# A change to a kernel

A Trainium2 kernel in raw Bass. Each change is traced through the code before it is run; then its result is given, and at the end why.

## The inputs

From the reference program:

~~~python
D_MODEL = 1024
BATCH = 1
SEQ = 1024
DEPTH = 1
D_MIX = D_MODEL
D_SGU = D_MIX // 2
SGU_GROUPS = 4
SGU_GROUP_DIM = D_SGU // SGU_GROUPS
CHUNK = 128
N_HEADS = 8
HEAD_DIM = (D_MIX - D_SGU) // N_HEADS
N_KV_HEADS = 2
GQA_GROUP = N_HEADS // N_KV_HEADS
ROT_DIM = HEAD_DIM // 4
ROPE_THETA = 500000.0
IDX_HEADS = 8
IDX_DIM = 64
TOPK_MAX = 256
Q_BLOCK = 128
D_FF = 4 * D_MODEL
EPS = 1e-6
COL_SIZES = (D_SGU, D_SGU,
             N_HEADS * HEAD_DIM,
             N_KV_HEADS * HEAD_DIM,
             N_KV_HEADS * HEAD_DIM,
             IDX_HEADS * IDX_DIM,
             IDX_DIM,
             IDX_HEADS)
D_IN = sum(COL_SIZES)
_first_inputs = first_inputs
_narrow_inputs = first_inputs
RWKV_WIDTH = D_MODEL // 2
RWKV_HEAD = 64
RWKV_HEADS = RWKV_WIDTH // RWKV_HEAD
DECAY_LORA = 64
AAA_LORA = 64
GATE_LORA = 128
LNX_EPS = 64e-5
DECAY_SCALE = math.exp(-0.5)
SSM_WIDTH = D_MODEL // 2
SSM_GROUP = 16
SSM_GROUPS = SSM_WIDTH // SSM_GROUP
SSM_STATE = 64
def setup_inputs(seed=0):
    out = dict(first_inputs(seed))
    for name, value in second_inputs(seed + 1).items():
        if name != "x":
            out[name + "_2"] = value
    return out
def setup_inputs(seed=0):
    import zlib
    import numpy as np
    out = dict(_drawn_inputs(seed))
    spreads = {}
    factors = {}
    for name, (base, spread) in spreads.items():
        noise = np.random.default_rng([zlib.crc32(name.encode()), seed]).standard_normal(out[name].shape)
        drawn = base * np.exp(spread * noise) if base else spread * noise
        out[name] = __import__('jax').numpy.asarray(drawn.astype(out[name].dtype))
    for name, factor in factors.items():
        out[name] = (out[name] * factor).astype(out[name].dtype)
    return out
~~~

## The kernel

This version passes the check below. Parts that the changes do not touch are left out, as marked.

~~~python
from contextlib import ExitStack
import numpy as np
import concourse.bass as bass
from concourse import mybir
P = 128
S = 1024
D = 1024
HALF = 512
KT = D // P
NT = S // P
D_SGU = 512
HEADS = 8
HD = 64
# ... lines 14 to 18 left out
CH = 64
# ... lines 20 to 61 left out
        self.sem = ctx.enter_context(nc.semaphore(name))
        self.n = 0
class Core:
    def __init__(self, nc, ctx, dram):
        self.nc, self.ctx, self.dram = nc, ctx, dram
        self.names = {}
        self.ring_order, self.ring_turn = [], 0
        self.psum = ctx.enter_context(nc.psum_tensor("psum", [P, 8, HALF], F32))
# ... lines 70 to 96 left out
    def sbuf(self, ctx, name, shape, dt=F32):
        n = self.names[name] = self.names.get(name, 0) + 1
        return ctx.enter_context(self.nc.sbuf_tensor(name if n == 1 else f"{name}_{n}", shape, dt))
    def turn_of_ring(self):
        turn, self.ring_turn = self.ring_turn, self.ring_turn + 1
        return 0 < turn < len(self.ring_order), (self.ring_order + [None])[min(turn + 1, len(self.ring_order))]
    def pair(self, ctx, name, shape):
        return [self.sbuf(ctx, name + part, shape, F32R)[:] for part in ("_high", "_low")]
    def flag(self, name):
        return Signal(self.nc, self.ctx, name)
# ... lines 107 to 109 left out
    def const(self, name):
        at, n = CONST_AT[name]
        return self.consts[:, at:at + n]
class Chain:
    def __init__(self, eng, of):
        self.eng, self.of, self.n = eng, of, of.n
    def step(self, ins):
        ins.then_inc(self.of.sem, 1)
        self.n += 1
        return self.n
    def wait(self, n=None):
        self.eng.wait_ge(self.of.sem, self.n if n is None else n)
# ... lines 122 to 138 left out
    K.setup.n = 32
def split(dve, chain, x, high, low):
    sem, value = chain
# ... lines 142 to 155 left out
def dense(nc, K, weights, n_tiles, kg, kt, rhs, width, step, on="scalar", post=None, parts=None, to_split=None,
# ... lines 157 to 165 left out
    total = n_tiles * kg
    psum = K.psum
    ahead, after = K.turn_of_ring()
# ... lines 169 to 171 left out
    def over_tiles(eng, tile, peel=0):
# ... lines 173 to 178 left out
    with ExitStack() as ctx:
# ... lines 180 to 184 left out
        def _(sp):
# ... lines 186 to 194 left out
            for to, of in side or []:
                sp.dma_start(to, of).then_inc(K.load_done.sem, 16)
# ... lines 197 to 201 left out
        def _(pe):
            def tile(i, j):
                pe.wait_ge(K.acc_free.sem, i * un + (accfree0 + j + 1))
                for g in range(kg):
# ... lines 206 to 212 left out
                    for k in range(kt):
# ... lines 214 to 217 left out
                        if parts:
                            high, low = tiles_of(parts[0]), tiles_of(parts[1])
# ... lines 220 to 228 left out
        def drain(eng):
            def tile(i, j):
                if post:
                    eng.wait_ge(K.posted.sem, i * un + (post0 + j + 1))
                eng.wait_ge(K.slab_used.sem, i * per + (used0 + RING + (j + 1) * kg))
                eng.wait_ge(K.setup.sem, 32)
                step(eng, acc(j), i * un + j, j % 2).then_inc(K.acc_free.sem, 1)
# ... lines 236 to 281 left out
def ada(nc, K, side):
    CHUNKS = 6
    with ExitStack() as ctx:
        act_c = K.sbuf(ctx, "silu_c", [P, KT])
        part = K.sbuf(ctx, "mod_parts", [P, 2, D])
# ... lines 287 to 290 left out
        _, after = K.turn_of_ring()
        with nc.Block() as block:
# ... lines 293 to 303 left out
            def _(dve):
                dve.wait_ge(K.act_done.sem, act0 + 1)
                with dve.Fori(0, loops) as i:
                    for s in range(per):
# ... lines 308 to 314 left out
                        w, to = K.ring[:, s % RING, :], part[:, c, :]
                        if k == 0:
                            ins = dve.tensor_scalar(to, w, act_c[:, 0:1], None, op0=ALU.mult)
                        else:
                            ins = dve.scalar_tensor_tensor(out=to, in0=w, scalar=act_c[:, k:k + 1], in1=to,
# ... lines 320 to 347 left out
        with nc.Block() as block:
            @block.vector
            def _(dve):
# ... lines 351 to 355 left out
                for at, gain in ((16, "g_post_mix"), (40, "g_post_ffn")):
                    ins = dve.tensor_tensor(out=K.mod[:, at:at + 8], in0=K.mod[:, at:at + 8],
# ... lines 358 to 360 left out
def rms_norm(nc, K, ctx, src, tiles, out, gain, bias=None, add=None, size=None, eps="eps",
             side=None, store=None):
    size = size or tiles * P
    with ExitStack() as ctx:
        sq = K.sbuf(ctx, "squares", [P, 2, S])
        odd = K.sbuf(ctx, "odd_squares", [P, S])
        root = K.sbuf(ctx, "root", [P, S])
        pairs = tiles // 2
# ... lines 369 to 371 left out
        with nc.Block() as block:
            if side or store is not None:
                @block.sync
                def _(sp):
# ... lines 376 to 379 left out
                    if store is not None:
                        for t in range(tiles):
                            sp.wait_ge(K.scaled.sem, scaled0 + t + 1)
                            sp.dma_start(store[:, t, :], out[:, t, :]).then_inc(K.store_done.sem, 16)
# ... lines 384 to 386 left out
            def _(act):
# ... lines 388 to 391 left out
                act.wait_ge(K.sq_used.sem, used0 + pairs)
# ... lines 393 to 409 left out
            def _(dve):
                for p in range(pairs):
# ... lines 412 to 414 left out
                    dve.tensor_tensor(out=odd[:], in0=x, in1=x, op=ALU.mult).then_inc(K.odd_ready.sem, 1)
# ... lines 416 to 420 left out
                dve.reciprocal(root[:], root[:]).then_inc(K.scale_ready.sem, 1)
                dve.wait_ge(K.scale_ready.sem, scale0 + 1)
                for t in range(tiles):
                    to = src if add is not None else out
# ... lines 425 to 443 left out
def move(nc, K, pairs):
    with nc.Block() as block:
        @block.sync
        def _(sp):
            for to, of in pairs:
                sp.dma_start(to, of).then_inc(K.load_done.sem, 16)
# ... lines 450 to 460 left out
    c(dve.tensor_scalar(turns, turns, MAGIC, None, op0=ALU.add))
# ... lines 462 to 468 left out
def rope(nc, K, x, tiles, cos, sin):
    with ExitStack() as ctx:
        turned = K.sbuf(ctx, "turned", [P, 2, S])
# ... lines 472 to 502 left out
def rope_values(nc, K, h, wa, val, w_idx, cos, sin):
    ready0, free0 = K.pe_done.n, K.dve_done.n
    with ExitStack() as ctx:
        pos_i = K.sbuf(ctx, "positions_int", [P, S], I32)
        angle = K.sbuf(ctx, "angle", [P, S])
        turns = K.sbuf(ctx, "turns", [P, S])
        load0, act0 = K.load_done.n, K.act_done.n
        values_copied = K.flag("values_copied").sem
        at = {}
        with nc.Block() as block:
            @block.sync
            def _(sp):
                sp.dma_start(pos_i[:], K.dram["positions"].broadcast_to([P, S])).then_inc(K.load_done.sem, 16)
# ... lines 516 to 556 left out
SCORED = [7, 4, 2, 6, 5, 3]
def index_scores(nc, K, rot, w_idx, score, bits):
    QI, KI, BANKS, RELUS = 5, 9, 4, 3
    steps = [(b, h) for b in SCORED for h in range(HEADS)]
    with ExitStack() as ctx:
        relu = K.sbuf(ctx, "relu_scores", [P, RELUS, S])
        scores_ready, relu_done, score_added, causal_done = (
            K.flag(n).sem for n in ("scores_ready", "relu_done", "score_added", "causal_done"))
        psum = K.psum
# ... lines 566 to 569 left out
        with nc.Block() as block:
            @block.tensor
            def _(pe):
                for i, (b, h) in enumerate(steps):
                    if i >= BANKS:
                        pe.wait_ge(relu_done, i - BANKS + 1)
                    rows, n = slice((h % 2) * HD, (h % 2 + 1) * HD), (b + 1) * P
# ... lines 577 to 592 left out
            def _(dve):
                for i, (b, h) in enumerate(steps):
# ... lines 595 to 599 left out
                    else:
                        dve.wait_ge(score_added, i)
                        ins = dve.scalar_tensor_tensor(out=s, in0=relu[:, i % RELUS, 0:n], scalar=w, in1=s,
# ... lines 603 to 605 left out
            def _(pool):
# ... lines 607 to 615 left out
                for a, b in enumerate(SCORED):
                    pool.wait_ge(score_added, HEADS * (a + 1))
# ... lines 618 to 620 left out
def select_and_gate(nc, K, parts, zu, zv, score, bits, rot):
    high, low = parts
    PER, GROUP = 2, 3
    slabs = 2 * RING
    ahead, after = K.turn_of_ring()
    assert ahead
    with ExitStack() as ctx:
# ... lines 628 to 636 left out
        step = ints("step_bits", [P, 31, 2 * GROUP])
        w = K.sbuf(ctx, "w_spatial", [P, 4, P])
        bias = K.sbuf(ctx, "b_spatial", [P, 4, P])
# ... lines 640 to 645 left out
        (slab_high, slab_split, token_gelued, gate_gelued, squared, root_made, inverted, normed, mask_made, mix_ready,
         mix_biased) = (K.flag(n).sem for n in (
             "gate_slab_high", "gate_slab_split", "token_gelued", "gate_gelued", "gate_squared", "gate_root",
             "gate_inverted", "gate_normed", "gate_mask_made", "mix_ready", "mix_biased"))
        with nc.Block() as block:
            @block.sync
            def _(sp):
                sp.dma_start(w[:], K.dram["w_spatial"]).then_inc(K.load_done.sem, 16)
                sp.dma_start(bias[:], K.dram["b_spatial"].broadcast_to([P, 4, P])).then_inc(K.load_done.sem, 16)
# ... lines 655 to 660 left out
            def _(pe):
# ... lines 662 to 684 left out
                pe.wait_ge(normed, NT)
# ... lines 686 to 693 left out
            def _(act):
                def split_high(s):
# ... lines 696 to 699 left out
                    act.activation(w_high[:, s % 2, :], K.ring[:, slot, :], ACT.Copy).then_inc(slab_high, 1)
# ... lines 701 to 704 left out
                def square(n):
# ... lines 706 to 708 left out
                    for g in range(4):
                        ins = act.activation(scrap[:, g * P:(g + 1) * P], zv[:, n, g * P:(g + 1) * P], ACT.Square,
                                             accum_out=ms[:, n, g:g + 1])
# ... lines 712 to 715 left out
                for n in range(NT):
# ... lines 717 to 722 left out
                for n in range(4, NT):
# ... lines 724 to 728 left out
                act.wait_ge(squared, NT)
                act.activation(ms[:], ms[:], ACT.Sqrt, scale=1.0 / P, bias=K.col("eps")).then_inc(root_made, 1)
                act.wait_ge(inverted, 1)
                for n in range(NT):
                    for g in range(4):
                        z = zv[:, n, g * P:(g + 1) * P]
                        ins = act.activation(z, z, ACT.Copy, scale=ms[:, n, g:g + 1])
                    ins.then_inc(normed, 1)
            @block.gpsimd
            def _(pool):
                pool.wait_ge(K.load_done.sem, load0 + 32)
                pool.tensor_tensor(out=w[:], in0=w[:], in1=K.const("t_ge_s").unsqueeze(1).broadcast_to([P, 4, P]),
                                   op=ALU.mult).then_inc(mask_made, 1)
                for m in range(8):
                    g, h = m // 2, m % 2
                    pool.wait_ge(mix_biased, m + 1)
                    pool.tensor_tensor(out=zu[:, g, h * HALF:(h + 1) * HALF], in0=mixed[:, m % 4, :],
                                       in1=zu[:, g, h * HALF:(h + 1) * HALF], op=ALU.mult).then_inc(K.pool_done.sem, 1)
            @block.vector
            def _(dve):
                c = Chain(dve, K.dve_done)
                cols = (slice(0, GROUP), slice(GROUP, 2 * GROUP))
# ... lines 751 to 755 left out
                def add_bias(m):
# ... lines 757 to 760 left out
                    dve.scalar_tensor_tensor(
                        out=mixed[:, m % 4, :].rearrange("p (n t) -> p n t", n=4),
                        in0=K.psum[:, m, :].rearrange("p (n t) -> p n t", n=4), scalar=K.col("g_sgu_v", g),
                        in1=bias[:, g:g + 1, :].broadcast_to([P, 4, P]), op0=ALU.mult, op1=ALU.add) \
                        .then_inc(mix_biased, 1)
                def keys(x, j):
                    b = SCORED[j]
                    return x[:, score_at(b):score_at(b + 1)]
                def count_above(j, at_least):
                    counted[j] = c.step(dve.tensor_scalar(keys(above, j), keys(score, j), at_least, None,
                                                          op0=ALU.is_ge, op1=ALU.add, accum_out=count[:, j:j + 1]))
# ... lines 772 to 774 left out
                def take_bit(g):
                    c.wait(counted[GROUP * g + GROUP - 1])
                    return c.step(dve.scalar_tensor_tensor(out=take[:, cols[g]], in0=count[:, cols[g]],
                                                           scalar=TOPK - 0.5, in1=below[:, cols[g]], op0=ALU.is_ge,
                                                           op1=ALU.not_equal))
                def add_bit(g, bit, taken):
                    c.wait(taken)
                    return c.step(dve.scalar_tensor_tensor(out=found[:, cols[g]], in0=take[:, cols[g]], scalar=bit,
                                                           in1=found[:, cols[g]], op0=ALU.logical_shift_left,
                                                           op1=ALU.bitwise_or))
                def next_test(g, bit, added):
                    c.wait(added)
                    tested[g] = c.step(dve.tensor_tensor(out=test[:, cols[g]], in0=found[:, cols[g]],
                                                         in1=step[:, bit, cols[g]], op=ALU.bitwise_or))
# ... lines 789 to 798 left out
                c(dve.tensor_tensor(out=step[:], in0=bits[:, 0, :].unsqueeze(2).broadcast_to(wide),
                                    in1=sign[:].unsqueeze(1).broadcast_to(wide), op=ALU.bitwise_and))
                c(dve.tensor_tensor(out=step[:], in0=step[:], in1=bits[:, 1, :].unsqueeze(2).broadcast_to(wide),
# ... lines 802 to 806 left out
                for bit in range(30, -1, -1):
# ... lines 808 to 810 left out
                    if i == 18:
                        dve.wait_ge(root_made, 1)
                        dve.reciprocal(ms[:], ms[:]).then_inc(inverted, 1)
# ... lines 814 to 818 left out
                        taken = take_bit(g)
                        if more:
                            count_test(other)
                        added = add_bit(g, bit, taken)
                        if more:
                            count_test(other + 1)
                        if bit:
                            next_test(g, bit - 1, added)
                        if more:
                            count_test(other + 2)
                c.wait()
                for j in range(2 * GROUP):
                    b = SCORED[j]
                    s, n = keys(score, j), (b + 1) * P
                    found_j = found[:, j:j + 1].bitcast(F32)
                    c.step(dve.tensor_scalar(keys(above, j), s, found_j, None, op0=ALU.is_gt, op1=ALU.add,
                                             accum_out=count[:, j:j + 1]))
                    equal_made = c.step(dve.tensor_scalar(equal[:, 0:n], s, found_j, None, op0=ALU.is_equal))
                    c.wait(equal_made - 1)
                    c.step(dve.tensor_scalar(need[:, j:j + 1], count[:, j:j + 1], -1.0, float(TOPK), op0=ALU.mult,
                                             op1=ALU.add))
                    c.wait(equal_made)
                    c(dve.tensor_tensor_scan(rank[:, 0:n], K.const("ones")[:, 0:1].broadcast_to([P, n]),
                                             equal[:, 0:n], 0.0, ALU.mult, ALU.add))
                    c(dve.scalar_tensor_tensor(out=equal[:, 0:n], in0=rank[:, 0:n], scalar=need[:, j:j + 1],
                                               in1=equal[:, 0:n], op0=ALU.is_le, op1=ALU.mult))
                    c(dve.scalar_tensor_tensor(out=s, in0=s, scalar=found_j, in1=equal[:, 0:n], op0=ALU.is_gt,
                                               op1=ALU.add))
                    c(dve.tensor_scalar(s, s, -NEVER, NEVER, op0=ALU.mult, op1=ALU.add))
                K.dve_done.n = c.n
    K.load_done.n += 32
    K.pool_done.n += 8
    K.slab_used.n += slabs
    for f in K.slab_loaded:
        f.n += 32
# ... lines 854 to 917 stand in the diff
                    for j in range(4):
# ... lines 919 to 935 stand in the diff
                def exponentials(i):
# ... lines 937 to 964 stand in the diff
                    b, u = steps[i]
# ... lines 966 to 996 stand in the diff
                    dve.wait_ge(root_made, a + 1)
                    dve.reciprocal(m, m).then_inc(inverted, 1)
                    dve.wait_ge(inverted, a + 1)
# ... lines 1000 to 1025 stand in the diff
        hidden = K.sbuf(ctx, "hidden", [P, FT, HALF])
        for half in range(S // HALF):
            at = half * HALF
            h_half = h[:, :, at:at + HALF]
            def square(dve, t, j):
                tile = hidden[:, bass.ds(t, 1), :]
                return dve.tensor_tensor(out=tile, in0=tile, in1=tile, op=ALU.mult)
            with ExitStack() as up:
                dense(nc, K, w_up, FT, 1, KT, None, HALF,
                      lambda eng, acc, t, j: eng.activation(hidden[:, bass.ds(t, 1), :], acc, ACT.Relu),
                      post=square, parts=K.pair(up, "h_half", [P, KT, HALF]), to_split=h_half)
            mlp_down(nc, K, hidden, w_down, h_half)
def mlp_down(nc, K, hidden, weights, out):
    PER, OUTS = 2, 4
    slabs = FT // PER
    total = slabs * (KT // OUTS)
    ahead, after = K.turn_of_ring()
    with ExitStack() as ctx:
        w_high = K.sbuf(ctx, "weight_high", [P, 2, PER * OUTS * P], F32R)
        w_low = K.sbuf(ctx, "weight_low", [P, 2, PER * OUTS * P], F32R)
        x_high = K.sbuf(ctx, "hidden_high", [P, 2, PER, HALF], F32R)
        x_low = K.sbuf(ctx, "hidden_low", [P, 2, PER, HALF], F32R)
        used0, high0, xhigh0, split0 = K.slab_used.n, K.slab_high.n, K.tile_high.n, K.slab_split.n
        loaded0 = [f.n for f in K.slab_loaded]
        def over_slabs(eng, per_slab):
            for g in range(KT // OUTS):
                with eng.Fori(0, slabs // RING) as i:
                    for s in range(RING):
                        per_slab(g, i, s)
        with nc.Block() as block:
            @block.sync
            def _(sp):
                if not ahead:
                    first_slabs(sp, K, weights, PER * OUTS * P)
                with sp.Fori(1, total // RING) as i:
                    for s in range(RING):
                        sp.wait_ge(K.slab_used.sem, i * RING + (used0 + s + 1))
                        sp.dma_start(K.ring[:, s, :], weights[i * RING + s]).then_inc(K.slab_loaded[s].sem, 16)
                prefetch(sp, K, after, used0, total)
# ... lines 1065 to 1077 left out
            def _(pe):
                def products(g, i, s, first, last):
                    pe.wait_ge(K.slab_split.sem, i * RING + (split0 + g * slabs + s + 1))
                    for kk in range(PER):
                        for t in range(OUTS):
                            at = slice((kk * OUTS + t) * P, (kk * OUTS + t + 1) * P)
                            for m, (w, x) in enumerate(((w_high, x_high), (w_high, x_low), (w_low, x_high))):
# ... lines 1085 to 1098 left out
            def _(act):
                for g in range(KT // OUTS):
                    act.wait_ge(K.slab_used.sem, used0 + RING + (g + 1) * slabs)
                    for t in range(g * OUTS, (g + 1) * OUTS):
                        act.activation(out[:, t, :], K.psum[:, t, :], ACT.Copy)
    K.slab_used.n += total
    K.slab_high.n += total
    K.slab_split.n += total
    K.tile_high.n += total
    for f in K.slab_loaded:
        f.n += 16 * total // RING
# ... lines 1110 to 1127 left out
def rwkv_features(nc, K, zm, gate, bonus, parts_dram, decay_dram):
    dram = K.dram
    with ExitStack() as ctx:
# ... lines 1131 to 1149 left out
        psum = K.psum
        def two(bank):
            return psum[:, bank:bank + 2, :].rearrange("p b f -> p (b f)")
        with nc.Block() as block:
            @block.sync
            def _(sp):
# ... lines 1156 to 1158 left out
                for j in range(WT):
# ... lines 1160 to 1165 left out
                    for half in range(2):
                        sp.dma_start(decay_dram[:, 2 * j + half, :], end[half * HD:(half + 1) * HD, j, :]) \
# ... lines 1168 to 1170 left out
            def _(pe):
                pe.wait_ge(K.load_done.sem, load0 + 32)
                pe.wait_ge(act_sem, act0 + 2)
                def lora(j):
                    cols = slice(j * P, (j + 1) * P)
                    if j:
                        pe.wait_ge(act_sem, drained(j - 1))
                    for h in range(2):
                        at = slice(h * HALF, (h + 1) * HALF)
# ... lines 1180 to 1184 left out
                def head_sums(x):
                    for h in range(2):
                        mm = pe.matmul(psum[:, 6 + h, :], K.const("head_ones"), x[:, h * HALF:(h + 1) * HALF],
# ... lines 1188 to 1271 left out
def shift_mix(nc, K, h, zm, side):
    with ExitStack() as ctx:
        one_less = K.sbuf(ctx, "one_less_mu", [P, SHIFT_TILES])
        before = K.sbuf(ctx, "z_before", [P, 2, S + 1])
# ... lines 1276 to 1284 left out
        def drain(eng, acc, t, j):
# ... lines 1286 to 1294 left out
def rwkv_chunks(nc, K, parts_dram, decay_dram, y):
    H = HEADS
    with ExitStack() as ctx:
        def buf(name, shape):
            return K.sbuf(ctx, name, list(shape))
        def signals(*names):
            return [K.flag(n).sem for n in names]
# ... lines 1302 to 1313 left out
        low = buf("a_low", (P, H, P))
# ... lines 1315 to 1326 left out
        psum = K.psum
# ... lines 1328 to 1342 left out
        with nc.Block() as block:
# ... lines 1344 to 1352 left out
            def _(pool):
                pool.wait_ge(K.load_done.sem, load0 + 32)
                def tile(i, s):
                    pool.wait_ge(m_made, count(i, s, 2, 1))
                    for c in range(2):
                        ins = pool.tensor_tensor(
# ... lines 1359 to 1363 left out
            def _(pe):
                pe.wait_ge(K.load_done.sem, load0 + 32)
                def tile(i, s):
# ... lines 1367 to 1382 left out
                    for m, part in enumerate((ALPHA, BETA_END, KAPPA_END, V_PART)):
# ... lines 1384 to 1388 left out
                        mm.then_inc(turned, 1)
# ... lines 1390 to 1429 left out
                    for h in range(H):
                        at, j = head(h)
                        o = psum[0:HD, 3 + h // 4, (h % 4) * P:(h % 4 + 1) * P]
                        pe.matmul(o, gu[:, 0, h * HD:(h + 1) * HD], abde[:, h, 1, :], start=(h % 4 == 0), stop=False,
                                  skip_group_check=True)
                        mm = pe.matmul(o, K.const("ident")[:, at], x[:, RHO, j, :], start=False, stop=(h % 4 == 3),
                                       skip_group_check=True)
                    mm.then_inc(pe_rho, 1)
                    for c in range(2):
                        o = psum[0:HD, 5 + c, :]
                        for h in range(H):
                            cols = slice(h * HD, (h + 1) * HD)
                            pe.matmul(o[:, cols], ends[:, c, 1, cols], tok[:, 1, cols], start=(h == 0), stop=False,
                                      skip_group_check=True)
# ... lines 1444 to 1446 left out
                            pe.matmul(o[:, cols], ends[:, c, 0, cols], gu[:, 1, cols], start=False, stop=False,
                                      skip_group_check=True)
                        for h in range(H):
                            cols = slice(h * HD, (h + 1) * HD)
                            mm = pe.matmul(o[:, cols], m_t[:, c, h, :], z[:, c, h, :], start=False, stop=(h == H - 1),
                                           skip_group_check=True)
# ... lines 1453 to 1455 left out
                    for odd in range(2):
                        o = psum[:, 7 if odd == 0 else 0, :]
                        for j in range(WT):
                            h = 2 * j + odd
                            pair = slice(j * P, (j + 1) * P)
                            cols = slice(j * P, (j + 1) * P)
                            pe.matmul(o[:, cols], tok[:, 1, pair], abde[:, h, 3, :], start=(j == 0), stop=False,
                                      skip_group_check=True)
                            pe.matmul(o[:, cols], gu[:, 1, pair], abde[:, h, 1, :], start=False, stop=False,
                                      skip_group_check=True)
# ... lines 1466 to 1474 left out
            def _(act):
                act.wait_ge(z_copied, 1)
                def tile(i, s):
                    for m in range(4):
                        act.wait_ge(turned, count(i, s, 4, m + 1))
                        of = psum[:, 6 + m % 2, :]
                        if m in (0, 3):
                            ins = act.activation(tok[:, m // 3, :], of, ACT.Copy)
                        else:
                            for c in range(2):
                                rows = slice(c * CH, (c + 1) * CH)
                                ins = act.activation(ends[rows, c, m - 1, :], of[rows], ACT.Copy)
                        ins.then_inc(copied, 1)
                    for lv in range(len(LEVELS)):
                        for q in range(2):
                            act.wait_ge(pe_w, count(i, s, 2 * len(LEVELS), 2 * lv + q + 1))
                            act.activation(W[:, 4 * q:4 * q + 4, :], four(3 * q), ACT.Copy).then_inc(w_copied, 1)
                    act.wait_ge(pe_bv, count(i, s, 1, 1))
                    act.activation(bv[:], psum[:, 6, :], ACT.Copy).then_inc(bv_copied, 1)
                    act.wait_ge(pe_gu, count(i, s, 1, 1))
                    act.activation(gu[:, 0, :], psum[:, 7, :], ACT.Copy, scale=-1.0)
                    act.activation(gu[:, 1, :], psum[:, 0, :], ACT.Copy, scale=-1.0).then_inc(gu_copied, 1)
                    act.wait_ge(pe_rho, count(i, s, 1, 1))
                    act.activation(rho[:, 0:4, :], four(3)[0:HD], ACT.Copy)
                    act.activation(rho[:, 4:8, :], four(4)[0:HD], ACT.Copy).then_inc(rho_copied, 1)
                body(act, tile)
            @block.vector
            def _(dve):
# ... lines 1503 to 1507 left out
                def tile(i, s):
# ... lines 1509 to 1518 left out
                        ins = dve.tensor_copy(m[:], K.const("ident").unsqueeze(1).broadcast_to([P, H, P]))
# ... lines 1520 to 1547 left out
                    for odd in range(2):
                        rows = slice(odd * HD, (odd + 1) * HD)
# ... lines 1550 to 1555 left out
def rwkv_finish(nc, K, y, bonus, gate):
    with ExitStack() as ctx:
        sq = K.sbuf(ctx, "centred_squares", [P, 2, S])
        root = K.sbuf(ctx, "head_root", [P, 2, S])
# ... lines 1560 to 1569 left out
        with nc.Block() as block:
# ... lines 1571 to 1589 left out
            def _(act):
# ... lines 1591 to 1596 left out
                for t in range(WT):
# ... lines 1598 to 1602 left out
                    act.activation(root[:, t % 2, :], two(4 + 2 * (t % 2)), ACT.Sqrt, scale=1.0 / HD,
                                   bias=K.col("lnx_eps")).then_inc(act_sem, 1)
# ... lines 1605 to 1625 left out
def ssm_prepare(nc, K, s5):
    mag, power, b_t, c_re, c_im, table = s5
    N = SSM_TILES
    with ExitStack() as ctx:
        def buf(name, shape=(P, N)):
            return K.sbuf(ctx, name, list(shape))
        dt, are, small, em, theta, turns, cos, sin, half = (
# ... lines 1633 to 1642 left out
        with nc.Block() as block:
            @block.sync
            def _(sp):
                for to, name in ((b_re, "b_re"), (b_im, "b_im"), (c_re, "c_re"), (c_im, "c_im")):
                    sp.dma_start(to[:], K.dram[name]).then_inc(K.load_done.sem, 16)
            @block.vector
            def _(dve):
# ... lines 1650 to 1714 left out
                for m in range(2):
                    dve.wait_ge(K.pe_done.sem, pe0 + m + 1)
                    for q in range(4):
                        rows = slice(32 * q, 32 * q + 32)
# ... lines 1719 to 1741 left out
def ssm_scan(nc, K, s5, u, h, ya, gate_dram):
    mag, power, b_t, c_re, c_im, table = s5
    N = SSM_TILES
    with ExitStack() as ctx:
# ... lines 1746 to 1754 left out
        (bu_ready, in_turned, in_summed, scanned, st_turned, st_summed, ph_scaled, ph_grown, c_used, y_summed,
         gate_made, gate_used, gate_stored, ph_started) = (K.flag(n).sem for n in names)
        psum = K.psum
        slab0, loaded0 = K.slab_used.n, [f.n for f in K.slab_loaded]
        ahead, after = K.turn_of_ring()
# ... lines 1760 to 1762 left out
        with nc.Block() as block:
# ... lines 1764 to 1780 left out
            def _(pe):
                def outputs(s):
# ... lines 1783 to 1785 left out
                    rows = slice(32 * (s % 4), 32 * (s % 4) + 32)
# ... lines 1787 to 1881 left out
            def _(act):
                def scale_phase(s):
                    if s >= 2:
                        act.wait_ge(st_turned, 4 * (s - 1))
                    for o in range(2):
                        act.activation(phase[:, s % 2, o, 0:P], table[:, o, s, :], ACT.Copy).then_inc(ph_started, 1)
                    act.wait_ge(ph_started, 2 * (s + 1))
                    er, ei = phase[:, s % 2, 0, :], phase[:, s % 2, 1, :]
                    for m in range(7, 10):
# ... lines 1891 to 1897 left out
                        act.activation(tmp[:, 1, 0:n], er[:, 0:n], ACT.Identity, scale=ps).then_inc(ph_scaled, 1)
# ... lines 1899 to 1915 left out
def combine(nc, K, ya, yb, ys, gate, gate_dram):
    dram = K.dram
    dve0 = K.dve_done.n
    with ExitStack() as ctx:
        stage = K.sbuf(ctx, "sigmoid", [P, 2, 2, HALF])
        def bias(t, half):
# ... lines 1922 to 1941 left out
def build(nc, dram):
    with ExitStack() as ctx:
        K = Core(nc, ctx, dram)
        full, narrow = KT * P, WT * P
        K.ring_order = [
            (dram["w_ada"], full), (dram["w_rot"], full), (dram["w_v"], full),
            (dram["w_out"], full), (dram["w_ff1"], full), (dram["w_ff2"], full), (dram["w_ff1"], full),
            (dram["w_ff2"], full), (dram["w_shift"], full), (dram["w_rwkv_proj"], narrow), (dram["w_u2"], full),
            (dram["w_gates"], full), (dram["w_glu"][0:KT], narrow), (dram["w_glu"][KT:2 * KT], narrow),
            (dram["w_out2"], full), (dram["w_ff_up"], full), (dram["w_ff_down"], full), (dram["w_ff_up"], full),
# ... lines 1952 to 1957 left out
        with ExitStack() as proj:
            rot = K.sbuf(proj, "q_k_qi_ki", [P, 10, S])
            val = K.sbuf(proj, "values", [P, NT, P])
# ... lines 1961 to 1965 left out
            with ExitStack() as inner:
                parts = K.pair(inner, "h", [P, KT, S])
                with ExitStack() as angles:
                    cos = K.sbuf(angles, "cos", [P, S])
                    sin = K.sbuf(angles, "sin", [P, S])
                    with ExitStack() as first:
                        w_val = K.sbuf(first, "w_val", [P, KT, 136])
                        rms_norm(nc, K, first, merged, KT, merged, lambda t: K.mod[:, 8 + t:9 + t],
                                 bias=lambda t: K.mod[:, t:t + 1], side=(w_val[:], dram["w_val"]))
# ... lines 1975 to 1984 left out
        with ExitStack() as mid:
# ... lines 1986 to 1993 left out
            rms_norm(nc, K, mid, x2, KT, merged, lambda t: K.mod[:, 32 + t:33 + t],
                     bias=lambda t: K.mod[:, 24 + t:25 + t])
# ... lines 1996 to 2035 left out
        with ExitStack() as last:
# ... lines 2037 to 2047 left out
            rms_norm(nc, K, last, x4, KT, merged, lambda t: K.col("norm_f_g", t),
                     store=dram["out"].rearrange("(t p) s -> p t s", p=P))
# ... lines 2050 to 2101 left out
    def by_token(w):
        return np.ascontiguousarray(w.reshape(KT, P, -1).transpose(1, 0, 2))
# ... lines 2104 to 2152 left out
def kernel(**inputs):
# ... lines 2154 to 2157 left out
    dram = {k[3:]: nc.dram_tensor(k, a.shape, mybir.dt.from_np(a.dtype), kind="ExternalInput").ap()
            for k, a in arrays.items()}
    name, shape = _OUT
    dram["out"] = nc.dram_tensor(name, shape, F32, kind="ExternalOutput").ap()
# ... lines 2162 to 2164 left out
~~~

## The check

Each version is built for the chip and then run in the instruction-level simulator with its race detector on. The run must end, and the outputs must be finite and agree with the reference within bounds. A version can fail by a data race, a semaphore race, a deadlock, NaN or inf, wrong values, a read of memory that it has not written, or a refusal by the build. The simulator fills memory that was never written with NaN and refuses most reads of bytes that still belong to an earlier tile.

## Change 1, to the kernel above

~~~diff
--- before.py
+++ after.py
@@ -854,64 +854,101 @@
 def attend(nc, K, rot, val, never, out):
     Q, KK = 0, 4
     LOGITS, TURNED, VALUES = 0, 4, 6
-    COPIES = 3
-    steps = [(b, u) for b in SCORED + [1, 0] for u in range(HEADS)]
-    halves = [1 if b < 4 else 2 for b, _ in steps]
-    def turns(i):
-        return sum(halves[:i])
+    COPIES, SUMS = 4, 4
+    order = SCORED + [1, 0]
+    steps = [(b, u) for b in order for u in range(HEADS)]
+    pairs = len(steps) // 2
+    banks = [(i, half) for i, (b, _) in enumerate(steps) for half in range(1 if b < 4 else 2)]
+    bank_of = {step: n for n, step in enumerate(banks)}
+    last_bank = [max(n for n, (of, _) in enumerate(banks) if of == i) for i in range(len(steps))]
     with ExitStack() as ctx:
-        logit = K.sbuf(ctx, "logits", [P, COPIES, S])
-        turned = K.sbuf(ctx, "p_turned_sbuf", [P, COPIES, NT, P])
+        logit = rot[:, 5:5 + COPIES, :]
+        turned = K.sbuf(ctx, "p_turned_sbuf", [P, 2, NT, 2, 4, P])
         low = K.sbuf(ctx, "minus_max", [P, 2, HEADS])
-        total = K.sbuf(ctx, "exp_sum", [P, 2, HEADS])
+        total = K.sbuf(ctx, "exp_sum", [P, SUMS, HEADS])
+        y_t = K.sbuf(ctx, "y_by_feature", [P, 2, HALF])
         y = K.sbuf(ctx, "y_by_token", [P, 2, HEADS, HD])
         scrap = K.sbuf(ctx, "square_out", [P, HEADS * HD])
         ms = K.sbuf(ctx, "mean_square", [P, 2])
-        (logits_ready, logits_masked, exp_done, p_turned, p_copied, pv_ready, sum_inverted, y_made, y_squared, root_made,
-         inverted, y_scaled, y_turned, y_stored) = (K.flag(n).sem for n in (
-             "logits_ready", "logits_masked", "exp_done", "p_turned", "p_copied", "pv_ready", "sum_inverted", "y_made",
-             "y_squared", "y_root_made", "y_inverted", "y_scaled", "y_turned", "y_stored"))
+        (logits_ready, logits_masked, exp_done, p_turned, p_copied_even, p_copied_odd, pv_ready, y_evicted, y_by_token,
+         sum_inverted, y_made, y_squared, root_made, inverted, y_scaled, y_turned, y_stored) = (K.flag(n).sem for n in (
+             "logits_ready", "logits_masked", "exp_done", "p_turned", "p_copied_even", "p_copied_odd", "pv_ready",
+             "y_evicted", "y_by_token", "sum_inverted", "y_made", "y_squared", "y_root_made", "y_inverted", "y_scaled",
+             "y_turned", "y_stored"))
         psum = K.psum
+        p_copied = (p_copied_even, p_copied_odd)
         def keys(bank, n):
             if n <= HALF:
                 return psum[:, bank, 0:n]
             return psum[:, bank:bank + 2, :].rearrange("p b f -> p (b f)")[:, 0:n]
+        def wait_copied(eng, n):
+            eng.wait_ge(p_copied[n % 2], n // 2 + 1)
+        def turned_bank(n):
+            i, half = banks[n]
+            b, u = steps[i]
+            k, width = 4 * half, min(4, b + 1 - 4 * half)
+            return (turned[:, (i // HEADS) % 2, k:k + width, u % 2, u // 2, :],
+                    psum[:, TURNED + n % 2, 0:width * P].rearrange("p (k t) -> p k t", t=P))
+        def copies_of(i, odd):
+            if not 0 <= i < len(steps):
+                return []
+            return [n for n in range(bank_of[(i, 0)], last_bank[i] + 1) if n % 2 == odd]
+        def wait_turned(eng, n):
+            i = banks[n][0]
+            eng.wait_ge(p_turned, n + 1)
+            if i >= 2 * HEADS:
+                eng.wait_ge(pv_ready, i // HEADS - 1)
         with nc.Block() as block:
             @block.tensor
             def _(pe):
-                def logits(i):
-                    b, u = steps[i]
-                    rows, j, n = slice((u % 2) * HD, (u % 2 + 1) * HD), u // 2, (b + 1) * P
-                    if i >= 2:
-                        pe.wait_ge(logits_masked, i - 1)
+                def logits(p):
+                    pair = (2 * p, 2 * p + 1)
+                    b = steps[2 * p][0]
+                    n = (b + 1) * P
                     for lo in range(0, n, HALF):
                         w = min(HALF, n - lo)
-                        mm = pe.matmul(psum[:, LOGITS + 2 * (i % 2) + lo // HALF, 0:w],
-                                       rot[rows, Q + j, b * P:(b + 1) * P], rot[rows, KK, lo:lo + w],
-                                       start=True, stop=True)
-                    mm.then_inc(logits_ready, 1)
+                        for i in pair:
+                            if lo == 0 and i >= 2:
+                                pe.wait_ge(logits_masked, i - 1)
+                            u = steps[i][1]
+                            rows = slice((u % 2) * HD, (u % 2 + 1) * HD)
+                            mm = pe.matmul(psum[:, LOGITS + 2 * (i % 2) + lo // HALF, 0:w],
+                                           rot[rows, Q + u // 2, b * P:(b + 1) * P], rot[rows, KK, lo:lo + w],
+                                           start=True, stop=True)
+                            if lo + w == n:
+                                mm.then_inc(logits_ready, 1)
                 def turn(i):
                     b = steps[i][0]
                     pe.wait_ge(exp_done, i + 1)
-                    for half in range(halves[i]):
-                        bank = turns(i) + half
-                        if bank >= 2:
-                            pe.wait_ge(p_copied, bank - 1)
+                    for half in range(1 if b < 4 else 2):
+                        n = bank_of[(i, half)]
+                        if n >= 2:
+                            wait_copied(pe, n - 2)
                         for k in range(4 * half, min(b + 1, 4 * half + 4)):
-                            mm = pe.transpose(psum[:, TURNED + bank % 2, (k % 4) * P:(k % 4 + 1) * P],
+                            mm = pe.transpose(psum[:, TURNED + n % 2, (k % 4) * P:(k % 4 + 1) * P],
                                               logit[:, i % COPIES, k * P:(k + 1) * P], K.const("ident"))
                         mm.then_inc(p_turned, 1)
-                def values(i):
-                    b, u = steps[i]
-                    a, g = i // HEADS, u % 2
-                    pe.wait_ge(p_copied, turns(i + 1))
-                    if u == 0 and a >= 2:
-                        pe.wait_ge(y_stored, a - 1)
-                    for k in range(b + 1):
-                        mm = pe.matmul(psum[:, VALUES + a % 2, u * HD:(u + 1) * HD], turned[:, i % COPIES, k, :],
-                                       val[:, k, g * HD:(g + 1) * HD], start=(u == 0 and k == 0),
-                                       stop=(u == HEADS - 1 and k == b), skip_group_check=True)
-                    mm.then_inc(pv_ready, 1)
+                def values(a, part):
+                    b = order[a]
+                    if part == 0:
+                        n = last_bank[HEADS * (a + 1) - 1]
+                        wait_copied(pe, n - 1)
+                        wait_copied(pe, n)
+                        if a >= 2:
+                            pe.wait_ge(y_stored, a - 1)
+                    for k in range(part * (b + 1) // 4, (part + 1) * (b + 1) // 4):
+                        for g in range(2):
+                            mm = pe.matmul(psum[g * HD:(g + 1) * HD, VALUES + a % 2, :], val[:, k, g * HD:(g + 1) * HD],
+                                           turned[:, a % 2, k, g].rearrange("p j t -> p (j t)"),
+                                           start=(k == 0), stop=(k == b), skip_group_check=True)
+                    if part == 3:
+                        mm.then_inc(pv_ready, 1)
+                def by_token(a):
+                    pe.wait_ge(y_evicted, a + 1)
+                    for j in range(4):
+                        mm = pe.transpose(psum[:, VALUES + a % 2, j * P:(j + 1) * P], y_t[:, a % 2, j * P:(j + 1) * P],
+                                          K.const("ident"))
+                    mm.then_inc(y_by_token, 1)
                 def turn_y(a):
                     pe.wait_ge(y_scaled, a + 1)
                     flat = y[:, a % 2].rearrange("p h d -> p (h d)")
@@ -919,17 +956,18 @@
                         mm = pe.transpose(psum[:, VALUES + a % 2, j * P:(j + 1) * P], flat[:, j * P:(j + 1) * P],
                                           K.const("ident"))
                     mm.then_inc(y_turned, 1)
-                n = len(steps)
-                logits(0)
-                for i in range(n + 2):
-                    if i + 1 < n:
-                        logits(i + 1)
-                    if 1 <= i <= n:
-                        turn(i - 1)
-                    if i >= 2:
-                        values(i - 2)
-                    if i >= HEADS and i % HEADS == 6:
-                        turn_y(i // HEADS - 1)
+                for p in range(pairs + 9):
+                    if p < pairs:
+                        logits(p)
+                    if 6 <= p < pairs + 6:
+                        values((p - 6) // 4, (p - 6) % 4)
+                    if 1 <= p <= pairs:
+                        turn(2 * p - 2)
+                        turn(2 * p - 1)
+                    if p >= 10 and p % 4 == 2:
+                        by_token((p - 10) // 4)
+                    if p >= 12 and p % 4 == 0:
+                        turn_y((p - 12) // 4)
                 turn_y(NT - 1)
             @block.scalar
             def _(act):
@@ -937,28 +975,34 @@
                     b, u = steps[i]
                     a, n = i // HEADS, (b + 1) * P
                     act.wait_ge(logits_masked, i + 1)
-                    if u == 0 and a >= 2:
-                        act.wait_ge(y_made, a - 1)
+                    if u == 0 and a >= SUMS:
+                        act.wait_ge(y_made, a - SUMS + 1)
                     act.activation(logit[:, i % COPIES, 0:n], logit[:, i % COPIES, 0:n], ACT.Exp, scale=-1.0,
-                                   bias=low[:, a % 2, u:u + 1], accum_out=total[:, a % 2, u:u + 1]) \
+                                   bias=low[:, a % 2, u:u + 1], accum_out=total[:, a % SUMS, u:u + 1]) \
                         .then_inc(exp_done, 1)
+                def evict(a):
+                    act.wait_ge(pv_ready, a + 1)
+                    act.activation(y_t[:, a % 2, :], psum[:, VALUES + a % 2, :], ACT.Copy).then_inc(y_evicted, 1)
                 def mean_square(a):
                     act.wait_ge(y_made, a + 1)
                     if a:
                         act.wait_ge(y_squared, a)
                     act.activation(scrap[:], y[:, a % 2].rearrange("p h d -> p (h d)"), ACT.Square,
                                    accum_out=ms[:, a % 2:a % 2 + 1]).then_inc(y_squared, 1)
-                def root(a):
                     act.wait_ge(y_squared, a + 1)
                     act.activation(ms[:, a % 2:a % 2 + 1], ms[:, a % 2:a % 2 + 1], ACT.Sqrt, scale=1.0 / (HEADS * HD),
                                    bias=K.col("eps")).then_inc(root_made, 1)
-                for i in range(len(steps)):
-                    exponentials(i)
-                    if i >= HEADS and i % HEADS == 4:
-                        mean_square(i // HEADS - 1)
-                        root(i // HEADS - 1)
-                mean_square(NT - 1)
-                root(NT - 1)
+                for i in range(len(steps) + 16):
+                    if i < len(steps):
+                        exponentials(i)
+                    for n in copies_of(i - 2, 1):
+                        to, of = turned_bank(n)
+                        wait_turned(act, n)
+                        act.activation(to, of, ACT.Copy).then_inc(p_copied_odd, 1)
+                    if i >= 20 and i % HEADS == 4:
+                        evict(i // HEADS - 2)
+                    if i >= 22 and i % HEADS == 6:
+                        mean_square(i // HEADS - 2)
             @block.vector
             def _(dve):
                 def mask(i):
@@ -966,31 +1010,20 @@
                     a, n = i // HEADS, (b + 1) * P
                     dve.wait_ge(logits_ready, i + 1)
                     if i >= COPIES:
-                        dve.wait_ge(p_turned, turns(i - COPIES + 1))
+                        dve.wait_ge(p_turned, last_bank[i - COPIES] + 1)
                     dve.tensor_tensor_reduce(out=logit[:, i % COPIES, 0:n], in0=keys(LOGITS + 2 * (i % 2), n),
                                              in1=never[:, score_at(b):score_at(b + 1)], scale=-HD ** -0.5,
                                              scalar=3.0e38, op0=ALU.add, op1=ALU.min,
                                              accum_out=low[:, a % 2, u:u + 1]).then_inc(logits_masked, 1)
-                def copy_turned(i):
-                    b = steps[i][0]
-                    for half in range(halves[i]):
-                        bank = turns(i) + half
-                        dve.wait_ge(p_turned, bank + 1)
-                        if i >= COPIES:
-                            dve.wait_ge(pv_ready, i - COPIES + 1)
-                        n = min(4, b + 1 - 4 * half)
-                        dve.tensor_copy(turned[:, i % COPIES, 4 * half:4 * half + n, :],
-                                        psum[:, TURNED + bank % 2, 0:n * P].rearrange("p (k t) -> p k t", t=P)) \
-                            .then_inc(p_copied, 1)
                 def divide(a):
                     dve.wait_ge(exp_done, HEADS * (a + 1))
-                    dve.reciprocal(total[:, a % 2, :], total[:, a % 2, :]).then_inc(sum_inverted, 1)
-                    dve.wait_ge(pv_ready, HEADS * (a + 1))
+                    dve.reciprocal(total[:, a % SUMS, :], total[:, a % SUMS, :]).then_inc(sum_inverted, 1)
+                    dve.wait_ge(y_by_token, a + 1)
                     dve.wait_ge(sum_inverted, a + 1)
                     if a >= 2:
                         dve.wait_ge(y_turned, a - 1)
                     dve.tensor_tensor(out=y[:, a % 2], in0=psum[:, VALUES + a % 2, :].rearrange("p (h d) -> p h d", d=HD),
-                                      in1=total[:, a % 2, :].unsqueeze(2).broadcast_to([P, HEADS, HD]), op=ALU.mult) \
+                                      in1=total[:, a % SUMS, :].unsqueeze(2).broadcast_to([P, HEADS, HD]), op=ALU.mult) \
                         .then_inc(y_made, 1)
                 def scale(a):
                     m = ms[:, a % 2:a % 2 + 1]
@@ -1000,26 +1033,25 @@
                     flat = y[:, a % 2].rearrange("p h d -> p (h d)")
                     dve.tensor_scalar(flat, flat, m, None, op0=ALU.mult).then_inc(y_scaled, 1)
                 def store(a):
-                    b = steps[HEADS * a][0]
+                    b = order[a]
                     dve.wait_ge(y_turned, a + 1)
                     dve.tensor_tensor(out=out[:, :, b * P:(b + 1) * P],
                                       in0=psum[:, VALUES + a % 2, :].rearrange("p (j t) -> p j t", t=P),
                                       in1=K.col("g_out_attn", 0, 4).unsqueeze(2).broadcast_to([P, 4, P]),
                                       op=ALU.mult).then_inc(y_stored, 1)
-                n = len(steps)
-                for i in range(n + 1):
-                    if i < n:
+                for i in range(len(steps) + 18):
+                    if i < len(steps):
                         mask(i)
-                    if i >= 1:
-                        copy_turned(i - 1)
-                    if i >= HEADS and i % HEADS == 3:
-                        divide(i // HEADS - 1)
-                    if i >= HEADS and i % HEADS == 5:
-                        scale(i // HEADS - 1)
-                    if i >= HEADS and i % HEADS == 7:
-                        store(i // HEADS - 1)
-                divide(NT - 1)
-                scale(NT - 1)
+                    for n in copies_of(i - 2, 0):
+                        to, of = turned_bank(n)
+                        wait_turned(dve, n)
+                        dve.tensor_copy(to, of).then_inc(p_copied_even, 1)
+                    if i >= 21 and i % HEADS == 5:
+                        divide(i // HEADS - 2)
+                    if i >= 23 and i % HEADS == 7:
+                        scale(i // HEADS - 2)
+                    if i >= 25 and i % HEADS == 1:
+                        store(i // HEADS - 3)
                 store(NT - 1)
 def squared_relu_mlp(nc, K, h, w_up, w_down):
     with ExitStack() as ctx:
~~~

### Trace

1. Hunks, in order.
 - Setup of `attend`: `logit` becomes `rot[:, 5:9, :]` with four copies. `turned` becomes [P, 2, 8, 2, 4, 128], `total` has four slots, and `y_t` is new. `p_copied` is split into even and odd semaphores, and `y_evicted` and `y_by_token` are new.
 - PE: `logits(p)` works on pairs (banks 0-3). `turn` uses banks 4 and 5. `values(a, part)` writes bank 6 + a%2 feature-major. `by_token` is new, and the main loop over `p` is new.
 - ACT: `exponentials` waits on `SUMS`, ACT copies odd banks, and `evict` is added. `root` is merged into `mean_square`.
 - DVE: `mask` waits on `last_bank`, and DVE copies even banks. `divide` waits on `y_by_token`. The loop is lengthened, with `store(NT - 1)` kept after it.

2. `logit` over `rot`: do live bytes lie there? Attention reads Q at 0..3 and KK at 4. Slots 5..8 are QI of `index_scores` (`QI, KI = 5, 9`), which ran in an earlier block. `mask(i)` writes slot 5 + i%4 before `exponentials(i)` and `turn(i)` read it. For i = 4 it waits `p_turned >= last_bank[0] + 1`. Step 0 has b = 7, so banks 0 and 1 and a wait of 2, which is both halves turned. Closed by that wait.

3. Space: `turned` is 2·8·2·4·128·4 = 65536 bytes per partition, against 12 KiB before. `logits` gives back 12 KiB and `y_t` adds 4 KiB, so growth is about 44 KiB. What is live around the call is in lines left out, so the total cannot be formed. The three further semaphores likewise cannot be summed.

4. `logits(p)`: for p = 1, steps 2 and 3. Step 2 waits `logits_masked >= 1` and step 3 waits `>= 2`, so banks 0-1 and 2-3 are free of steps 0 and 1. Row tiles 0-63 and 64-127 write different banks, as the Trainium skill's PSUM page demands of row tiles. On the last `lo`, step 2 increments before step 3, and matmuls complete in order. Closes.

5. Turned banks: `turn` for bank n waits `wait_copied(pe, n - 2)`, that is `p_copied[n%2] >= (n-2)//2 + 1`. Even banks are copied only by DVE and odd only by ACT, each in rising n, so each count names one copy. DVE reads bank 4 and ACT reads bank 5, so there is no collision between them. `width` for b = 4, half 1 is 1, and `(k % 4)` writes the same 128 columns.

6. Reuse of `turned[a%2]`: `wait_turned` for step 16 asks `pv_ready >= 1`, which is block 0's last product. `values(a, 0)` waits the last two banks of step 8a+7, one from each engine, and each semaphore is cumulative. Closes.

7. `values`: is every block started and ended? For b = 0 the bounds are 0,0,0,0,1, so part 3 holds k = 0. For b = 2 they are 0,0,1,2,3. Part 3 is never empty, so `mm` exists. Output for g = 0 covers partitions 0-63 and for g = 1 covers 64-127. The two accumulation groups lie in different quadrants, so by the PSUM page neither `start` clears the other's bits. The contraction is [128 keys, 64] against [128 keys, 512], one full bank. Legal.

8. Layout: `y_t` holds row g·64+d and column j·128+t. `by_token` turns each j into column j·128+g·64+d, which is u·64+d for u = 2j+g. The division by `total[:, a%4, u]` therefore meets the right head.

9. Reuse of `y_t`, `total` and `ms`. `evict(a)` follows `values(a)`, whose part 0 waited `y_stored >= a-1`, hence after `by_token(a-2)`. `total` slot a%4 waits `y_made >= a-3`, which is block a-4's division. `divide(a)` waits `y_turned >= a-1`, so `y` and then `ms` are past block a-2's scaling. Closes.

10. Deadlock: `by_token(a)` is at p = 4a+10 and needs ACT iteration 8a+20. That needs pair 4a+10 (issued first in that p), and the copies before it need step 8a+18, turned earlier in that p. `turn_y(a)` at p = 4a+12 needs `scale(a)` at DVE i = 8a+23. That needs pair 4a+11 and step 8a+21, turned at p = 4a+11. `values(a, 0)` at p = 4a+6 needs `store(a-2)` at DVE i = 8a+9, with `turn_y(a-2)` at p = 4a+4. Turning step 8a+1 at p = 4a+1 needs step 8a's copy, which needs `values(a-2, 3)` at p = 4a+1, issued before the turn. No cycle.

11. Tail of the loops. PE: `range(pairs + 9)` is 0..40. `by_token` fires at 10, 14, .., 38, giving 0..7. `turn_y` fires at 12, 16, .., 40, and p = 40 gives (40-12)//4 = 7. After the loop the kept line `turn_y(NT - 1)` issues `turn_y(7)` again. DVE: `range(82)` ends at 81; `store` fires at 25, .., 81, and 81 gives 10-3 = 7. The kept `store(NT - 1)` repeats it. ACT ends at 79, with `evict(7)` at 76 and `mean_square(7)` at 78, once each.

12. Is the repeat harmless? The first `turn_y(7)` writes bank 6+1 = 7 and raises `y_turned` to 8. The second waits only `y_scaled >= 8`, already met, and again writes all four column ranges of bank 7. The first `store(7)` waits `y_turned >= 8` and then reads all of bank 7 on DVE. Nothing makes the second set of transposes wait for that `y_stored`. Nothing makes the first store wait for `y_turned` 9. The second store also waits only for 8. So PE writes and DVE reads of bank 7, same quadrants, are unordered. The hunk's line counts (17 old, 18 new) confirm that `turn_y(NT - 1)` stays as context.

13. Would it show as wrong values instead? Both passes write the same numbers, so values alone need not betray it. By the PSUM page, a TensorE write and a VectorE read on one bank × quadrant at once collide. The wait on `y_turned` is fed by one engine in order, so it is no semaphore race.

14. Weighing: banks, slots, layout and progress all close through block 6. The certain fault is the doubled `turn_y(7)` against `store(7)` on PSUM bank 7, with no ordering on any schedule. The only thing that could come first is a refusal over space or semaphores (step 3), whose totals the printed lines do not show. The forecast is a data race reported at the end of `attend`.

Verdict before the run: it fails with a data race (chance of passing: 4 in 100).

### Result

The version failed with a data race.

~~~text
PsumBankConflict: PSUM bank conflict (core 0): DVE READ(psum) and the earlier PE WRITE(psum) both use PSUM bank 7, partitions 0-31, and nothing orders them: the earlier instruction is PE instruction #1640 and engine DVE is only synchronized with PE instructions through #1636.
Prior Instruction I-4153 :  PE Matmult out=[dt.float32@psum_set+3968:[[4096, 128], [1, 128]]] in=[dt.float32@consts_set:[[640, 128], [1, 128]], dt.float32@y_by_token_set+896:[[1024, 128], [1, 128]]] start_tensor_calc=True stop_tensor_calc=True is_transpose=True tile_size=(128, 128) tile_position=(0, 0)  update:S[y_turned]++1
Current Instruction I-4882 : DVE TensorTensor wait:S[y_turned]>=8 out=[dt.float32@merged_set+4096:[[8192, 128], [1024, 4], [1, 128]]] in=[dt.float32@psum_set+3584:[[4096, 128], [1, 512]], dt.float32@cols_set+72:[[238, 128], [1, 4], [0, 128]]] op=AluOpType.mult  update:S[y_stored]++1
~~~

## Trying a fix

Steps 11 and 12 found it: the kept `turn_y(NT - 1)` repeats `turn_y(7)`. PE instruction #1640, at psum 3968, is the repeat's last transpose into bank 7; `y_turned` >= 8 orders DVE only through #1636, the first call's end. Both repeated calls must go.

~~~diff
--- before.py
+++ after.py
@@ -969,5 +969,4 @@
                     if p >= 12 and p % 4 == 0:
                         turn_y((p - 12) // 4)
-                turn_y(NT - 1)
             @block.scalar
             def _(act):
@@ -1053,5 +1052,4 @@
                     if i >= 25 and i % HEADS == 1:
                         store(i // HEADS - 3)
-                store(NT - 1)
 def squared_relu_mlp(nc, K, h, w_up, w_down):
     with ExitStack() as ctx:
~~~

The loops already issue `turn_y(7)` at p = 40 and `store(7)` at i = 81, so each block is turned and stored once, and no transpose follows the eighth increment of `y_turned`. No later wait needs a ninth count of `y_turned` or `y_stored`. The build has accepted the space. The remaining risk is a fault in a later part or in the values, which the stop in `attend` would have hidden; it looks small. Chance of passing: 93 in 100.

The patched version passed the check.

The patched version passed, so the fault is gone and nothing hidden behind it showed in the simulator; it was not run on a chip. The patch cures it and gives up only repeated work. The tail `turn_y` makes the unordered writes of bank 7. No run tested the two deletions apart.

## Why change 1 failed

The rule comes from the message and the Trainium skill's PSUM page: accesses of two engines to one bank and quadrant must be ordered. Before the change, the last in-loop `turn_y` was at i = 62 and the last `store` at i = 63, both for block 6. The tail lines were then block 7's only calls, so one set of transposes preceded its reader. A chip is exposed too: on overlap that page gives `PSUM_COLLISION` and mostly wrong reads.

The trace in hindsight. The forecast was right, by the right cause. Steps 11 and 12 decided it.

Step 10 has one false statement: "Turning step 8a+1 at p = 4a+1 needs step 8a's copy". That holds only where b >= 4. With one bank per step, n - 2 belongs to step 8a-1, and step 8a's copy is first needed by step 8a+2 at p = 4a+2. Its conclusion of no cycle is unaffected. Step 6 is also too broad: "the last two banks of step 8a+7" holds only where b >= 4. With one bank per step, n - 1 belongs to step 8a+6, but the two waits still cover the last copy of each engine, so the step closes as it says.

Step 3 left space open because of left-out lines. The run got past the build, and the patched version, with the same buffers and semaphores, passed, so both fit. That pass also supports the conclusions of steps 4 to 10 in the simulator.

To carry over. When a software-pipelined loop's range is lengthened to drain its last block inside, compute each staged call's last index and check it against every call left after the loop, including unchanged context lines. A repeated PSUM write that no wait orders against another engine's read of the same bank and quadrant is a bank conflict even if the values are identical.
